# A change to a kernel

A Trainium2 kernel in Tile. Each change is traced through the code before it is run; then its result is given, and at the end why.

## The inputs

From the reference program:

~~~python
D_MODEL = 1024
BATCH = 1
SEQ = 256
DEPTH = 1
CTX_LEN = 256
GRID_W = 64
N_RET_HEADS = 4
RET_QK_DIM = 256
RET_V_DIM = 512
RET_CHUNK = 128
N_MLA_HEADS = 8
MLA_Q_RANK = 384
MLA_KV_RANK = 256
MLA_QK_NOPE = 128
MLA_QK_ROPE = 64
MLA_V_DIM = 128
Q_BLOCK = 128
N_EXPERTS = 32
TOP_K = 4
D_FF_EXPERT = D_MODEL
SWIGLU_LIMIT = 7.0
SWIGLU_ALPHA = 1.702
MOE_BLOCK = 128
ROPE_BASE = 10000.0
EPS = 1e-6
IN_COLS = (2 * N_RET_HEADS * RET_QK_DIM + 2 * N_RET_HEADS * RET_V_DIM
           + MLA_Q_RANK + MLA_KV_RANK + MLA_QK_ROPE + 2 * D_MODEL)
kernel_name = 'hybrid_retention_mla_moe_dit_block'
~~~

The reference program's inputs, by name, type and shape:

~~~text
x: float32 [1, 256, 1024]
c: float32 [1, 1024]
ctx: float32 [1, 256, 1024]
c_ctx: float32 [1024]
norm1_g: float32 [1, 1024]
norm2_g: float32 [1, 1024]
ada_w: float32 [1, 1024, 6144]
ada_b: float32 [1, 6144]
w_in: float32 [1, 1024, 8896]
ret_decay_fwd: float32 [1, 4]
ret_decay_bwd: float32 [1, 4]
mla_q_norm_g: float32 [1, 384]
mla_w_uq: float32 [1, 384, 1536]
mla_kv_norm_g: float32 [1, 256]
mla_w_ukv: float32 [1, 256, 2048]
w_branch_ret: float32 [1, 2048, 1024]
w_branch_mla: float32 [1, 1024, 1024]
w_out: float32 [1, 1024, 1024]
router_w: float32 [1, 1024, 32]
router_b: float32 [1, 32]
exp_w_gu: float32 [1, 32, 1024, 2048]
exp_b_gu: float32 [1, 32, 2048]
exp_w_down: float32 [1, 32, 1024, 1024]
exp_b_down: float32 [1, 32, 1024]
final_norm_g: float32 [1024]
~~~

## The kernel

This version passes the check below. Parts that the changes do not touch are left out, as marked.

~~~python
import math
from contextlib import ExitStack
import numpy as np
import concourse.bass as bass
import concourse.tile as tile
from concourse import mybir
from concourse._compat import with_exitstack
F32 = mybir.dt.float32
F32R = mybir.dt.float32r
BF = mybir.dt.bfloat16
I32 = mybir.dt.int32
AF = mybir.ActivationFunctionType
OP = mybir.AluOpType
AX = mybir.AxisListType
PSUM = bass.MemoryType.PSUM
D = 1024
T = 256
TA = 512
KD = D // 128
RH = 4
MH = 8
E = 32
CAP = 64
EG = 2
NBLK = T // CAP
RINGS = 3, 1, 4, 1
# ... lines 27 to 51 left out
def hybrid_block(ctx: ExitStack, tc: tile.TileContext, A, out, dbg=None):
    nc = tc.nc
    dbg = dbg or {}
    def enter(stack, name, bufs=1, **kw):
        return stack.enter_context(tc.tile_pool(name=name, bufs=bufs, **kw))
# ... lines 57 to 68 left out
    def pt_(shape=(128, 512), name="ps"):
        return psum[0].tile(list(shape), F32, name=name, bufs={"ps": 8 if len(psum) == 1 else 2, "gu": 2, "sum": 1}[name])
# ... lines 71 to 74 left out
    accp = enter(ctx, "accp", side="right")
    firsts = ExitStack()
    first = [enter(firsts, f"first{i}", side="right", reuse_waits="tile") for i in range(2)]
# ... lines 78 to 89 left out
    x0 = sp.tile([128, 4, D], F32, name="x0")
# ... lines 91 to 110 left out
    ident = cst.tile([128, 128], F32, name="ident")
    nc.vector.tensor_scalar(ident, jp, 0.0, None, op0=OP.is_equal)
# ... lines 113 to 116 left out
    one32 = cst.tile([128, E], F32, name="one32")
    nc.vector.memset(one32, 1.0)
    magic = cst.tile([128, 8], I32, name="magic")
    nc.vector.memset(magic, 0x5f3759df)
    slot = cst.tile([128, CAP], F32, name="slot")
    nc.gpsimd.iota(slot, pattern=[[1, CAP]], base=0, channel_multiplier=0,
                   allow_small_or_imprecise_dtypes=True)
    def transpose(dst, src):
        n = src.shape[0]
        nc.tensor.transpose(dst, src, ident[:n, :n])
    def rsqrt(p, ss, n, mul, name="rs_y"):
        v = p.tile([128, n], F32, name="rs_v")
        w = p.tile([128, n], F32, name="rs_w")
        y = p.tile([128, n], F32, name=name)
        t = p.tile([128, n], F32, name="rs_t")
        b = p.tile([128, n], I32, name="rs_b")
        nc.vector.tensor_scalar(v, ss, mul, EPS, op0=OP.mult, op1=OP.add)
        nc.vector.tensor_scalar(b, v.bitcast(I32), 1, None, op0=OP.logical_shift_right)
        nc.vector.tensor_scalar(w, v, -0.5, None, op0=OP.mult)
        nc.vector.tensor_tensor(y.bitcast(I32), magic[:, :n], b, op=OP.subtract)
        for _ in range(3):
            if n > 2:
                nc.vector.tensor_tensor(t, y, y, op=OP.mult)
                nc.vector.tensor_tensor(t, t, w, op=OP.mult)
                nc.vector.scalar_tensor_tensor(y, t, 1.5, y, op0=OP.add, op1=OP.mult)
                continue
            for i in range(n):
                c = slice(i, i + 1)
                nc.vector.scalar_tensor_tensor(t[:, c], y[:, c], w[:, c], y[:, c], op0=OP.mult, op1=OP.mult)
            for i in range(n):
                c = slice(i, i + 1)
                nc.vector.scalar_tensor_tensor(y[:, c], t[:, c], 1.5, y[:, c], op0=OP.add, op1=OP.mult)
        return y
# ... lines 150 to 153 left out
    rp = pt_()
# ... lines 155 to 164 left out
    def gain_cols():
        rp = pt_()
# ... lines 167 to 171 left out
        bp = pt_((128, 4, 16))
        for j in range(4):
            transpose(bp[:, j, 0:12], adab[:, 128 * j:128 * j + 128])
        for h in range(2):
            s = slice(4 * h, 4 * h + 4)
# ... lines 177 to 180 left out
    ada = fk.tile([128, 2, 2048], F32, name="ada")
# ... lines 182 to 184 left out
    def step(fn, spec=None):
        steps.append((spec, fn))
    def run_steps():
# ... lines 188 to 194 left out
        at = [0]
# ... lines 196 to 207 left out
        for spec, fn in steps:
# ... lines 209 to 213 left out
            if fn is None:
                continue
            if spec is None:
# ... lines 217 to 239 left out
    def split(src, n):
        wp.append(wp.pop(0))
        both = wp[-1].tile([128, 2, 1024], F32R, name="ws")
        hi, lo = both[:, 0], both[:, 1]
        nc.scalar.activation(hi[:, :n], src, AF.Copy)
        nc.vector.tensor_tensor(lo[:, :n], src, hi[:, :n].bitcast(F32), op=OP.subtract)
        return hi, lo
    def split_ps(hi, lo, ps):
        nc.scalar.activation(hi, ps, AF.Copy)
        nc.vector.tensor_tensor(lo, ps, hi.bitcast(F32), op=OP.subtract)
    def mm3(ps, a, b, start, stop):
        nc.tensor.matmul(ps, a[0], b[0], start=start, stop=False, skip_group_check=True)
        nc.tensor.matmul(ps, a[0], b[1], start=False, stop=False, skip_group_check=True)
        nc.tensor.matmul(ps, a[1], b[0], start=False, stop=stop, skip_group_check=True)
    B = {}
    def bank(*names, shape=(128, 512)):
        for n in names:
            B[n] = pt_(shape)
    sel = sp.tile([128, 2], F32, name="sel")
    def ada_begin():
        bank("ap0")
        nc.vector.tensor_reduce(sel, ident.rearrange("p (g r) -> p r g", g=4)[:, 0:2], axis=AX.X, op=OP.add)
    early = {}
    def early_tile(n):
        if n % 2 == 0:
            if n // 2 < 2:
                early[n // 2] = first[n // 2].tile([128, 2, 1024], F32, name="w")
            else:
                early[2] = accp.tile([128, 2, 2, D], F32, name="w")[:, 0]
        return early[n // 2][:, n % 2]
    def ada_quarter(q, k2s):
        for k2 in k2s:
            def f(w, k2=k2):
                for k in range(2):
                    kk = 2 * k2 + k
                    g = kk % 4
                    nc.tensor.matmul(B["ap0"][32 * g:32 * g + 32], sT[:, kk], w[:, 512 * k:512 * k + 512],
                                     start=(kk < 4), stop=(kk >= 4), skip_group_check=True)
            step(f, (A["ada_w"][0], 256 * k2, 2, [(256 * q, 256), (1024 + 256 * q, 256)], True,
                     (lambda n=4 * q + k2: early_tile(n)) if 4 * q + k2 < 6 else None))
    def ada_out():
        ap0 = B["ap0"]
        nc.vector.tensor_copy(ada0[:, 0:256], ap0[:, 0:256])
        nc.scalar.activation(ada0[:, 256:512], ap0[:, 256:512], AF.Copy)
    def ada_mod(q):
        ps = pt_((128, 2, 2, 2))
        for c in range(4):
            nc.tensor.matmul(ps[:, c // 2, c % 2], ada0[:, 128 * c:128 * c + 128], sel, start=True, stop=True)
        ks = slice(2 * q, 2 * q + 2)
        g = mod1[:, 0, :, ks]
        nc.vector.tensor_tensor(mod1[:, 1, :, ks], ps[:, 0].rearrange("p k r -> p r k"),
                                bsc[:, 1, None, ks].to_broadcast([128, 2, 2]), op=OP.add)
        nc.vector.tensor_tensor(g, ps[:, 1].rearrange("p k r -> p r k"),
                                g1c[:, None, ks].to_broadcast([128, 2, 2]), op=OP.mult)
        nc.vector.tensor_tensor(g, g, bsc[:, 0, None, ks].to_broadcast([128, 2, 2]), op=OP.add)
    def ada_start():
        nc.gpsimd.memset(ada, 0.0)
        nc.gpsimd.dma_start(ada[0:1].rearrange("o q n -> o (q n)"), A["ada_b"][:, 2048:6144])
    ada_start()
    ada_todo = [(q, k, i) for q in range(2) for k in range(KD) for i in range(2)]
    def more_ada(n):
        for _ in range(n):
            q, k, i = ada_todo.pop(0)
            def f(w, q=q, k=k, i=i):
                a = ada[:, q, 1024 * i:1024 * i + 1024]
# ... lines 305 to 307 left out
    def norm_factors():
        ss = sp.tile([128, 4], F32, name="ss")
        for t in range(4):
            junk = sp.tile([128, D], F32, name="junk")
            nc.scalar.activation(junk, x0[:, t], AF.Square, accum_out=ss[:, t:t + 1])
        return rsqrt(sp, ss, 4, 1.0 / D)
    def norm_rows(r1):
        for t in range(4):
            xt = x0[:, t]
            if t % 2:
                nc.scalar.activation(xt, xt, AF.Copy, scale=r1[:, t:t + 1])
            else:
                nc.vector.tensor_scalar(xt, xt, r1[:, t:t + 1], None, op0=OP.mult)
    def xn_transposes(k2):
        for u in range(2):
            ps = pt_((128, 2, 256))
# ... lines 324 to 328 left out
            if u:
                nc.scalar.activation(dst, ps, AF.Copy)
# ... lines 331 to 334 left out
    def modulate(u, ks):
        for k in ks:
            s = slice(256 * u, 256 * u + 256)
            hf = sp.tile([128, 256], F32, name="hf", bufs=4)
# ... lines 339 to 348 left out
    def block(jobs, k2, ks, hi, lo):
        for k in ks:
            kk = 2 * k2 + k
            for name, cut, t, a, b, first in jobs:
                s = slice(128 * t, 128 * t + 128)
                mm3(cut(B[name]), (hh[:, kk, s], hl[:, kk, s]), (hi[:, k, a:b], lo[:, k, a:b]),
                    start=(kk == 0 and first), stop=(kk == KD - 1))
    def whole(p):
        return p
    def filler(c0, names, done):
        got = {}
        def piece(kk):
            k = kk % 2
            def f(*w):
# ... lines 363 to 367 left out
                for t, n in enumerate(names):
                    s = slice(128 * t, 128 * t + 128)
# ... lines 370 to 378 left out
    def matmul2(names, wname, r0, c0, src, k0, first, last):
        def f(hi, lo):
            ah, al = src()
            for t in range(2):
                s = slice(128 * t, 128 * t + 128)
                for k in range(2):
                    mm3(B[names[t]], (ah[:, k0 + k, s], al[:, k0 + k, s]), (hi[:, k], lo[:, k]),
                        start=(first and k == 0), stop=(last and k == 1))
# ... lines 387 to 436 left out
        step(lambda q=q: block(cq_jobs, q, range(2), *got["cq"]))
# ... lines 438 to 442 left out
        step(lambda q=q: block(kv_jobs, q, range(1), *got["kv"]))
        ada_quarter(q + 1, range(2, 4))
        step(ada_out)
        step(lambda q=q: block(kv_jobs[:2], q, range(1, 2), *got["kv"]))
        step(lambda q=q: begin(q + 1))
        step(lambda q=q: block(kv_jobs[2:], q, range(1, 2), *got["kv"]))
    step(lambda: ahead.__setitem__(0, AHEAD))
    M, R = {}, {}
    def open_mla():
# ... lines 452 to 459 left out
        M["mT"] = [p.tile([128, MH, T], F32R, name="w") for p in first]
# ... lines 461 to 464 left out
        accs = accp.tile([128, 2, 2, D], F32, name="w")
# ... lines 466 to 468 left out
    def t2k(shape):
        turn[0] += 1
        if turn[0] % 6 < 2:
            return M["mp2"].tile(list(shape), F32, name="t2k", bufs=2)
# ... lines 473 to 479 left out
    def cq_norm():
# ... lines 481 to 484 left out
        for t in range(2):
            junk = t2k([128, 512])
            nc.scalar.activation(junk[:, :384], B[PCQ[t]][:, :384], AF.Square, accum_out=sq[:, t:t + 1])
        rq = rsqrt(mp, sq, 2, 1.0 / 384)
# ... lines 489 to 493 left out
    def cq_rows():
        cqh, cql = M["cq"]
        for t in range(2):
            ps = pt_((128, 3, 128))
# ... lines 498 to 500 left out
            nc.vector.tensor_tensor(f, ps, qgc[:, :, None].to_broadcast([128, 3, 128]), op=OP.mult)
            s = slice(128 * t, 128 * t + 128)
            split_ps(cqh[:, :, s], cql[:, :, s], f)
    def ckv_norm():
# ... lines 505 to 507 left out
        for t in range(4):
            junk = t2k([128, 512])
            nc.scalar.activation(junk[:, :256], B[PKV[t]][:, :256], AF.Square, accum_out=sk[:, t:t + 1])
        rk = rsqrt(mp, sk, 4, 1.0 / 256)
        M["n"] = []
        rows = mp.tile([128, 4, 256], F32, name="pth")
        for t in range(4):
# ... lines 515 to 517 left out
            else:
                nc.scalar.activation(n, B[PKV[t]][:, :256], AF.Copy, scale=rk[:, t:t + 1])
# ... lines 520 to 536 left out
    def ckv_rows():
        ckh, ckl = M["ck"]
        for u in range(2):
            ps = pt_((128, 2, 256))
# ... lines 541 to 543 left out
            s = slice(256 * u, 256 * u + 256)
            for k in range(2):
                nc.scalar.activation(ckh[:, k, s], ps[:, k], AF.Copy, scale=kvgc[:, k:k + 1])
                nc.vector.scalar_tensor_tensor(ckl[:, k, s], ps[:, k], kvgc[:, k:k + 1], ckh[:, k, s].bitcast(F32),
                                               op0=OP.mult, op1=OP.subtract)
    def kr_rows():
        ps = pt_()
        for t in range(4):
            transpose(ps[:, 128 * t:128 * t + 128], M["kr"][:, t].rearrange("p a b -> p (a b)"))
        nc.scalar.activation(M["krh"], ps, AF.Copy)
# ... lines 554 to 566 left out
    def q_up(quad, kks):
# ... lines 568 to 581 left out
        for k in kks:
            def f(hi, lo, k=k):
# ... lines 584 to 587 left out
                for p in range(2):
                    for i in range(2):
                        s = slice(192 * (2 * p + i), 192 * (2 * p + i) + 128)
                        mm3(B["pq%d" % p][:, i], (hi[:, 0, s], lo[:, 0, s]), (cqh[:, k], cql[:, k]),
                            start=(i + k == 0), stop=(k == 2))
                for t in range(2):
                    s = slice(128 * t, 128 * t + 128)
# ... lines 595 to 607 left out
    def q_rot(pair):
        ps = pt_((128, 4, 128))
# ... lines 610 to 612 left out
        nc.scalar.activation(qr, ps, AF.Copy)
        nc.vector.tensor_tensor(qr[64:128], ps[64:128], qr[64:128].bitcast(F32), op=OP.subtract)
        M["qr"] = qr
    def kv_up(pair):
        def f(*wkv):
            ckh, ckl = M["ck"]
            kn = []
            for i in range(2):
                pk = pt_()
                for k in range(2):
                    s = slice(256 * i, 256 * i + 128)
# ... lines 624 to 628 left out
            for u in range(2):
                pv = pt_((128, 2, 2, 128))
                for j in range(2):
                    t = 2 * u + j
                    s = slice(128 * t, 128 * t + 128)
# ... lines 634 to 636 left out
                us = slice(2 * u, 2 * u + 2)
# ... lines 638 to 640 left out
    def scores(pair):
        qnh, qnl = M["q", pair]
        M["pe"] = {}
        for t in range(2):
            s = slice(128 * t, 128 * t + 128)
            pss = [pt_(), pt_()]
            for i in range(2):
                mm3(pss[i], (qnh[:, i, s], qnl[:, i, s]), M["kn"][i], start=True, stop=False)
            for i in range(2):
                q = M["qr"][:, 2 * t + i]
                nc.tensor.matmul(pss[i], q, M["krh"], start=False, stop=False, skip_group_check=True)
                nc.tensor.matmul(pss[i], q, M["krl"], start=False, stop=True, skip_group_check=True)
            for i in range(2):
                psc = pss[i]
                st = M["mp2"].tile([128, 4], F32, name="smx", bufs=4)
                nc.vector.tensor_reduce(st[:, 0:1], psc, axis=AX.X, op=OP.max)
                nc.vector.tensor_scalar(st[:, 1:2], st[:, 0:1], -MLA_SCALE, None, op0=OP.mult)
                pe = t2k([128, TA])
                nc.scalar.activation(pe, psc, AF.Exp, bias=st[:, 1:2], scale=MLA_SCALE, accum_out=st[:, 2:3])
# ... lines 660 to 663 left out
    def attend_rows():
        pts = M["pts"] = [[M["mp"].tile([128, 4, 256], F32R, name=n) for n in ("pth", "ptl")],
               [M["mp2"].tile([128, 4, 256], F32R, name="kn") for _ in range(2)]]
        for i in range(2):
            for t in range(2):
                ps = pt_((128, 4, 128))
                for j in range(4):
                    transpose(ps[:, j], M["pe"][t, i][0][:, 128 * j:128 * j + 128])
                s = slice(128 * t, 128 * t + 128)
                split_ps(pts[i][0][:, :, s], pts[i][1][:, :, s], ps)
    def attend(pair):
        mTh, mTl = M["mT"]
        pts = M["pts"]
        for i in range(2):
            head = 2 * pair + i
            po = pt_()
# ... lines 680 to 708 left out
        step(lambda pair=pair: scores(pair))
# ... lines 710 to 719 left out
        step(lambda pair=pair: attend(pair))
# ... lines 721 to 746 left out
    def branch_mla_out(c):
        cs = slice(512 * c, 512 * c + 512)
        for t in range(2):
            a = M["acc"][:, t, cs]
# ... lines 751 to 757 left out
        step(lambda c=c: branch_mla_out(c))
    ret, ret_early = ExitStack(), ExitStack()
    rows_pool = ExitStack()
    def open_ret():
# ... lines 762 to 766 left out
        tabr = first[1].tile([128, 2048], F32, name="w")
# ... lines 768 to 775 left out
        R["ht"] = [htp.tile([128, 4, D], F32R, name=n) for n in ("hth", "htl")]
    def rows_back(ks, alone=False):
        for k in ks:
            for dst, srct in zip(R["ht"], (hh, hl)):
                ps = pt_((128, 4, 128))
                for t in range(4):
                    transpose(ps[:, t], srct[:, k, 128 * t:128 * t + 128].bitcast(F32))
                if srct is hh or alone:
                    nc.scalar.activation(dst[:, :, 128 * k:128 * k + 128], ps, AF.Copy)
                else:
                    nc.vector.tensor_copy(dst[:, :, 128 * k:128 * k + 128], ps)
    def r_rows():
        rh = R["qp"].tile([128, 4, 256], F32R, name="ath")
        rl = R["qp"].tile([128, 4, 256], F32R, name="atl")
        for t in range(2):
            ps = pt_((128, 4, 128))
            for j in range(4):
                transpose(ps[:, j], R["r"][t][:, 128 * j:128 * j + 128])
            s = slice(128 * t, 128 * t + 128)
            split_ps(rh[:, :, s], rl[:, :, s], ps)
        R["rr"] = rh, rl
    def branch(h, c, done, before=None):
# ... lines 798 to 808 left out
    def add_branch(h):
        def f(c, t, dst, ps):
            if h == 0:
                nc.scalar.activation(dst, ps, AF.Copy)
# ... lines 813 to 828 left out
    def rotate():
        R["ra"] = []
        for t in range(2):
# ... lines 832 to 836 left out
            nc.vector.tensor_tensor(ra, f.rearrange("p (q n) -> p q n", q=2),
                                    R["cos"][:, t][:, None].to_broadcast([128, 2, 256]), op=OP.mult)
            for i in range(2):
                nc.vector.tensor_tensor(rb[:, :, :, i], f5[:, :, :, 1 - i],
                                        s4[:, :, i][:, None].to_broadcast([128, 2, 2, 64]), op=OP.mult)
# ... lines 842 to 844 left out
        nc.scalar.activation(kc, B["ck"], AF.Copy)
        R["kc"] = kc
    def qk_rows():
        both = first[0].tile([128, 2, 4, 256], F32R, name="w")
        qkT = [both[:, i] for i in range(2)]
        kcT = [R["qe2"].tile([128, 2, 256], F32R, name=n) for n in ("gth", "gtl")]
        for t in range(2):
            ps = pt_((128, 4, 128))
            for j in range(4):
                transpose(ps[:, j], R["ra"][t].rearrange("p q n -> p (q n)")[:, 128 * j:128 * j + 128])
            s = slice(128 * t, 128 * t + 128)
            split_ps(qkT[0][:, :, s], qkT[1][:, :, s], ps)
        ps = pt_((128, 2, 256))
# ... lines 858 to 862 left out
    def ret_scores():
# ... lines 864 to 866 left out
        for u in range(2):
            pss = pt_((128, 2, 256))
            for j in range(2):
                s = slice(128 * j, 128 * j + 128)
# ... lines 871 to 874 left out
            us = slice(2 * u, 2 * u + 2)
# ... lines 876 to 878 left out
    def against_rows(q):
        ath, atl = R["at"]
        hth, htl = R["ht"]
        pgt = pt_((128, 2, 256))
        for i in range(2):
            ds_ = slice(256 * q + 128 * i, 256 * q + 128 * i + 128)
# ... lines 885 to 893 left out
    def ret_norm(h):
        so = R["qe"].tile([128, 2], F32, name="so")
        for t in range(2):
            junk = R["qe2"].tile([128, 512], F32, name="tg")
            nc.scalar.activation(junk, B[("po0", "po1")[t]], AF.Square, accum_out=so[:, t:t + 1])
        ro = rsqrt(R["qe"], so, 2, 1.0 / 512)
# ... lines 900 to 982 left out
        step(lambda h=h: ret_norm(h))
    def merge(c, t, dst, ps):
        m = M["acc"][:, t, 512 * c:512 * c + 512]
        nc.vector.scalar_tensor_tensor(dst, dst, 1.0, ps, op0=OP.add, op1=OP.mult)
# ... lines 987 to 994 left out
    def add_ring(n, order=None, others=(), **kw):
        new = [enter(ctx, f"ring{len(slots) + i}", reuse_waits="tile", **kw) for i in range(n)] + list(others)
        slots.extend(new[i] for i in order or range(len(new)))
        for _ in new:
            fetch()
    def load_gu(wgu, j):
        w = wtile()
        nc.sync.dma_start(w, wgu[256 * j:256 * j + 256].rearrange("(p r) n -> p (r n)", r=2))
        return w
    def load_down(wdn, j):
        w = wtile()
        nc.sync.dma_start(w, wdn[512 * j:512 * j + 512].rearrange("(p r) n -> p (r n)", r=4))
        return w
    def in_parts(src, j, nr, n):
        w = wtile()
        rows = src[128 * nr * j:128 * nr * j + 128 * nr].rearrange("(p r) n -> p r n", r=nr)
        for r in range(nr):
            nc.sync.dma_start(w[:, n * r:n * r + n], rows[:, r])
        return w
    fetched = []
    todo = [(f, A[name][0, e], i) for e in range(E)
            for f, name, n in ((load_gu, "exp_w_gu", 4), (load_down, "exp_w_down", 2)) for i in range(n)]
    todo[-6:] = [((lambda s, j: in_parts(s, j, 2, 2048)) if f is load_gu else (lambda s, j: in_parts(s, j, 4, 1024)), src, i)
                 for f, src, i in todo[-6:]]
    def fetch():
        f, src, i = todo.pop(0)
        fetched.append(f(src, i))
    def take(f, src, i):
        if src is not None:
            return f(src, i)
        if not fetched:
            fetch()
        return fetched.pop(0)
    nring = [0]
    def wtile():
        r = slots[nring[0] % len(slots)]
        nring[0] += 1
        return r.tile([128, 4096], F32, name="w")
    O = {}
    tmps = ExitStack()
    def open_ring():
        hps.close()
        firsts.close()
        add_ring(RINGS[0], side="right")
    def open_late():
        rows_pool.close()
        late = O["late"] = enter(ctx, "late", side="right", reuse_waits="tile")
        O["x"] = late.tile([128, 2, D], F32, name="x")
        nc.gpsimd.dma_start(O["x"], A["x"].rearrange("o (t p) d -> p (o t) d", p=128))
        O["rw"] = late.tile([128, KD, E], F32, name="ct")
        nc.gpsimd.dma_start(O["rw"].rearrange("p (j r) e -> p j r e", r=2),
                            A["router_w"][0].rearrange("(j p r) e -> p j r e", p=128, r=2))
        O["rbias"] = late.tile([128, E], F32, name="rbias")
        src = A["router_b"]
        nc.gpsimd.dma_start(O["rbias"], bass.AP(tensor=src.tensor, offset=src.offset, ap=[[0, 128], [1, E]]))
        O["gate2"] = late.tile([128, 512], F32, name="gate2")
        O["mod2"] = late.tile([128, 2, KD], F32, name="mod2")
        O["gate1"] = [late.tile([128, 512], F32, name="xg", bufs=3) for _ in range(2)]
    def close_early():
        ret_early.close()
        add_ring(RINGS[1], side="right")
        halves.append(enter(ctx, "halves", side="right", reuse_waits="tile"))
        both = halves[0].tile([128, 2, 2, KD // 2, T], F32R, name="w")
        for q in range(2):
            O["m", q] = both[:, q, 0], both[:, q, 1]
    halves = []
    def open_out():
        ret.close()
        dump("merged", M["acc"])
        O["tmp"] = enter(tmps, "tmp", side="right", reuse_waits="tile")
    def gates():
        mod2 = O["mod2"]
        rows = pt_()
        for g, part in enumerate((ada[:, 1, 0:512], ada[:, 1, 512:1024], ada[:, 0, 1024:1536], ada[:, 0, 1536:2048])):
            nc.tensor.matmul(rows[32 * g:32 * g + 32], one32, part, start=True, stop=True)
        row = O["late"].tile([128, 512], F32, name="xg", bufs=3)
        nc.scalar.activation(row, rows, AF.Copy)
        for i in range(2):
            ps = pt_()
            nc.tensor.matmul(ps, one32[:, 0:1].to_broadcast([128, 128]), ada[:, 0, 512 * i:512 * i + 512],
                             start=True, stop=True)
            nc.scalar.activation(O["gate1"][i], ps, AF.Copy)
        ps = pt_()
        for i in range(2):
            nc.tensor.matmul(ps[64 * i:64 * i + 64], one32[:, 0:1].to_broadcast([128, 64]),
                             ada[:, 1, 1024 + 512 * i:1536 + 512 * i], start=True, stop=True)
        nc.scalar.activation(O["gate2"], ps, AF.Copy)
        pc = pt_((128, 4, 4, 32))
        for c in range(4):
            transpose(pc[:, c].rearrange("p a b -> p (a b)"), pairs(row, 2)[:, c // 2, c % 2])
        for g in range(2):
            nc.vector.scalar_tensor_tensor(mod2[:, 0, 4 * g:4 * g + 4], pc[:, :, g, 0], 1.0, g2c[:, 4 * g:4 * g + 4],
                                           op0=OP.add, op1=OP.mult)
            nc.vector.tensor_copy(mod2[:, 1, 4 * g:4 * g + 4], pc[:, :, 2 + g, 0])
    def router_weights():
        mod2, rw, rbias = O["mod2"], O["rw"], O["rbias"]
        ps = pt_()
        for k in range(KD):
            nc.tensor.matmul(ps[:, :E], mod2[:, 1, k:k + 1].to_broadcast([128, 128]), rw[:, k],
                             start=(k == 0), stop=(k == KD - 1))
        nc.vector.tensor_tensor(rbias, rbias, ps[:, :E], op=OP.add)
        nc.vector.tensor_tensor(rw, rw, mod2[:, 0][:, :, None].to_broadcast([128, KD, E]), op=OP.mult)
    def merged_rows(q):
        mh, ml = O["m", q]
        for k2 in range(2):
            ps = pt_((128, 2, 256))
            for i in range(2):
                k = 4 * q + 2 * k2 + i
                for t in range(2):
                    transpose(ps[:, i, 128 * t:128 * t + 128], M["acc"][:, t, 128 * k:128 * k + 128])
            o = slice(2 * k2, 2 * k2 + 2)
            nc.scalar.activation(mh[:, o], ps, AF.Copy, scale=0.5)
            nc.vector.scalar_tensor_tensor(ml[:, o], ps, 0.5, mh[:, o].bitcast(F32), op0=OP.mult, op1=OP.subtract)
    def w_out(q, c):
        for k2 in range(2 * q, 2 * q + 2):
            matmul2((("y00", "y01"), ("y10", "y11"))[c], "w_out", 256 * k2, 512 * c, lambda: O["m", q],
                    2 * (k2 - 2 * q), k2 == 0, k2 == 3)
    def residual(c):
        x = O["x"]
        cs = slice(512 * c, 512 * c + 512)
        if c == 0:
            O["ty"] = O["late"].tile([128, 512], F32, name="xg", bufs=3)
        for t in range(2):
            ty = O["ty"]
            nc.vector.tensor_tensor(ty, B[("y%d0" % c, "y%d1" % c)[t]], O["gate1"][c], op=OP.mult)
            nc.vector.tensor_tensor(x[:, t, cs], x[:, t, cs], ty, op=OP.add)
    def load_bdn():
        O["bdn"] = O["late"].tile([128, 512], F32, name="xg", bufs=3)
        for h in range(2):
            nc.scalar.dma_start(O["bdn"][64 * h:64 * h + E], A["exp_b_down"][0, :, 512 * h:512 * h + 512])
    def x2_rows(c):
        x, tmp = O["x"], O["tmp"]
        cs = slice(512 * c, 512 * c + 512)
        if c == 0:
            O["s2"] = O["late"].tile([128, 2, 2], F32, name="s2")
            bank("lg", shape=(128, 2, E))
        def square(t):
            junk = tmp.tile([128, 512], F32, name="jk")
            nc.scalar.activation(junk, x[:, t, cs], AF.Square, accum_out=O["s2"][:, t, c:c + 1])
        def turned(t):
            ps = pt_((128, 4, 128))
            for j in range(4):
                transpose(ps[:, j], pairs(x[:, t, cs], 2)[:, j // 2, j % 2])
            dst = O["x2T", c, t] = tmp.tile([128, 4, 128], F32, name="x2T", bufs=4)
            nc.scalar.activation(dst, ps, AF.Copy)
        for t in range(2):
            for f in (square, turned) if c else (turned, square):
                f(t)
            if c:
                router(0, (t,))
    def router(c, ts=range(2)):
        for t in ts:
            for j in range(4):
                nc.tensor.matmul(B["lg"][:, t], O["x2T", c, t][:, j], O["rw"][:, 4 * c + j],
                                 start=(c + t + j == 0), stop=(c == 1 and j == 3), skip_group_check=True)
    step(open_out)
# ... lines 1151 to 1157 stand in the diff
    step(load_bdn)
    matmul2(("y10", "y11"), "w_out", 512, 512, lambda: O["m", 1], 0, False, False)
    step(lambda: x2_rows(0))
    matmul2(("y10", "y11"), "w_out", 768, 512, lambda: O["m", 1], 2, False, True)
    step(lambda: residual(1))
    step(lambda: x2_rows(1))
    step(lambda: bank("spare"))
    keep_clock(CLK[5])
# ... lines 1166 to 1172 stand in the diff
        shp = [128, 2, ne, CAP]
        nc.vector.tensor_tensor(oh[:, :, :ne], pos[:, :, :, None].to_broadcast(shp),
                                slot[:, None, None, :].to_broadcast(shp), op=OP.is_equal)
    s2s = late.tile([128, 2], F32, name="s2s")
    nc.vector.tensor_reduce(s2s, O["s2"], axis=AX.X, op=OP.add)
    r2 = rsqrt(late, s2s, 2, 1.0 / D, "r2")
    lgt = tmp.tile([128, 2, E], F32, name="lgt")
    for t in range(2):
        nc.vector.scalar_tensor_tensor(lgt[:, t], B["lg"][:, t], r2[:, t:t + 1], rbias, op0=OP.mult, op1=OP.add)
    dump("lgt", lgt)
    r2s = late.tile([128, 2, 2], F32R, name="r2s")
    nc.scalar.activation(r2s[:, 0], r2, AF.Copy)
    nc.gpsimd.tensor_tensor(r2s[:, 1], r2, r2s[:, 0].bitcast(F32), op=OP.subtract)
    banks.close()
    psum.insert(0, enter(ctx, "psum2", space=PSUM, reuse_waits="tile"))
    total = pt_((128, 2, D), "sum")
    bank("spare")
    def gu_bias(pick_row):
        g_, u_ = pt_(name="gu"), pt_(name="gu")
        halves = [(g_, 0, 0), (g_, 1, 512), (u_, 0, 1024), (u_, 1, 1536)]
        for ps, h, c in halves:
            nc.tensor.matmul(ps[64 * h:64 * h + 64], pick_row(c // 512).to_broadcast([128, CAP]), bgu,
                             start=True, stop=False, skip_group_check=True)
        return halves
    def row_of(e):
        return lambda q: ident[:, 32 * q + e:32 * q + e + 1]
    begun = [gu_bias(row_of(0))]
    keep_warm(CLK[6])
    m8 = tmp.tile([128, 2, 8], F32, name="m8")
    sel = tmp.tile([128, 2, E], F32, name="sel")
    selb = tmp.tile([128, 2, E], BF, name="selb")
    eq = tmp.tile([128, 2, E], F32, name="eq")
    cum = tmp.tile([128, 2, E], F32, name="cum")
    above = tmp.tile([128, 2], F32, name="above")
    for t in range(2):
        nc.vector.max(m8[:, t], lgt[:, t])
    v4 = m8[:, :, 3:4].to_broadcast([128, 2, E])
    nc.vector.tensor_tensor(sel, lgt, v4, op=OP.is_gt)
    nc.vector.tensor_tensor(eq, lgt, v4, op=OP.is_equal)
    nc.vector.tensor_reduce(above, sel, axis=AX.X, op=OP.add)
    for t in range(2):
        nc.vector.tensor_tensor_scan(cum[:, t], one32, eq[:, t], above[:, t:t + 1], op0=OP.mult, op1=OP.add)
    nc.vector.scalar_tensor_tensor(eq, cum, 4.0, eq, op0=OP.is_le, op1=OP.mult)
    nc.vector.tensor_tensor(selb, sel, eq, op=OP.add)
    pp = pt_((128, 3, E))
    nc.tensor.matmul(pp[:, 0], upper, selb[:, 0], start=True, stop=True)
    nc.tensor.matmul(pp[:, 1], ones, selb[:, 0], start=True, stop=False)
    nc.tensor.matmul(pp[:, 1], upper, selb[:, 1], start=False, stop=True)
    nc.tensor.matmul(pp[:, 2], ones, selb[:, 0], start=True, stop=False)
    nc.tensor.matmul(pp[:, 2], ones, selb[:, 1], start=False, stop=True)
    keep_warm(CLK[7])
    posm = late.tile([128, 2, E], F32, name="posm")
    nc.vector.scalar_tensor_tensor(posm, pp[:, 0:2], 1.0, selb, op0=OP.add, op1=OP.mult)
    nc.vector.tensor_scalar(posm, posm, -1.0, None, op0=OP.add)
    big = late.tile([128, 1], F32, name="big")
    nc.vector.tensor_reduce(big, pp[:, 2], axis=AX.X, op=OP.max)
    bigi = late.tile([128, 1], I32, name="bigi")
    nc.vector.tensor_copy(bigi, big)
    def oh_tile():
        return late.tile([128, 2, EG, CAP], F32R, name="oh", bufs=2)
    oh0 = oh_tile()
    one_hot(oh0, posm[:, :, 0:EG], EG)
    gt1 = late.tile([128, 2, E], F32, name="gate")
    zs = tmp.tile([128, 2], F32, name="zs")
    negm = tmp.tile([128, 2], F32, name="negm")
    ex = tmp.tile([128, 2, E], F32, name="ex")
# ... lines 1239 to 1242 left out
    nc.vector.tensor_reduce(zs, ex, axis=AX.X, op=OP.add)
    nc.vector.reciprocal(zs, zs)
    nc.vector.tensor_tensor(gt1, ex, zs[:, :, None].to_broadcast([128, 2, E]), op=OP.mult)
    dump("gate", gt1)
    tmps.close()
    xp = enter(ctx, "xp", side="right", reuse_waits="tile")
    xp2 = enter(ctx, "xp2", 2, side="right", reuse_waits="tile")
    add_ring(RINGS[3], side="right")
    def slot_scale(oh, ne):
        w = ne * CAP
        ps = pt_()
        for t in range(2):
            for i in range(2):
                nc.tensor.matmul(ps[:, :w], r2s[:, i, t:t + 1].to_broadcast([128, 128]),
                                 oh[:, t, :ne].rearrange("p e s -> p (e s)"), start=(t + i == 0), stop=(t + i == 2))
        rb = xp.tile([128, EG * CAP], F32, name="rb")
        nc.scalar.activation(rb[:, :w], ps[:, :w], AF.Copy)
        return rb
    def gather(oh, rb, xg, k4, ne):
        w = ne * CAP
        ps = pt_((128, 4, EG * CAP))
        for t in range(2):
            rhs = oh[:, t, :ne].rearrange("p e s -> p (e s)").bitcast(F32)
            for i in range(4):
                k = 4 * k4 + i
                nc.tensor.matmul(ps[:, i, :w], pairs(x[:, t], 4)[:, k // 2, k % 2], rhs,
                                 start=(t + i == 0), stop=(t == 1), skip_group_check=True)
        n = xg[:, :, :w]
        nc.vector.tensor_tensor(n, ps[:, :, :w], rb[:, None, :w].to_broadcast([128, 4, w]), op=OP.mult)
        for i in range(4):
            k = 4 * k4 + i
            if i % 2:
                nc.scalar.activation(xg[:, i, :w], xg[:, i, :w], AF.Identity, scale=mod2[:, 0, k:k + 1],
                                     bias=mod2[:, 1, k:k + 1])
            else:
                nc.vector.tensor_scalar(xg[:, i, :w], xg[:, i, :w], mod2[:, 0, k:k + 1], mod2[:, 1, k:k + 1],
                                        op0=OP.mult, op1=OP.add)
    def xg_tile():
        return late.tile([128, 4, EG * CAP], F32, name="xg", bufs=3)
    def slot_rows(oh, i, g):
        ct = late.tile([128, T], F32R, name="ct")
        gs = late.tile([128, 1], F32, name="gs")
        ps = pt_()
        for t in range(2):
            for h in range(2):
                o = oh[:, t, i].bitcast(F32)
                nc.tensor.matmul(ps[64 * h:64 * h + 64, 128 * t:128 * t + 128], o, ident,
                                 start=(t == 0), stop=True, skip_group_check=True)
                nc.tensor.matmul(ps[64 * h:64 * h + 64, T:T + 1], o, g[:, t], start=False, stop=(t == 1),
                                 skip_group_check=True)
# ... lines 1293 to 1304 stand in the diff
        for k in range(KD):
            if mid and k == MID:
                mid()
            if k % 2 == 0:
                w = take(load_gu, wgu, k // 2)
            for ps, h, c in halves:
                c += 2048 * (k % 2)
                nc.tensor.matmul(ps[64 * h:64 * h + 64], xg[k // 4][:, k % 4, sl], w[:, c:c + 512],
                                 start=False, stop=(k == KD - 1), skip_group_check=True)
        ga = xp.tile([128, 512], F32, name="ga")
        up = xp.tile([128, 512], F32, name="up")
        nc.vector.tensor_scalar(ga, g_, LIMIT, None, op0=OP.min)
        nc.scalar.activation(g_, ga, AF.Tanh, scale=0.5 * ALPHA)
        nc.vector.tensor_scalar(up, u_, LIMIT, -LIMIT, op0=OP.min, op1=OP.max)
        nc.vector.scalar_tensor_tensor(up, up, 1.0, ga, op0=OP.add, op1=OP.mult)
        nc.vector.scalar_tensor_tensor(up, g_, 1.0, up, op0=OP.add, op1=OP.mult)
        return up
    def hidden(up, mid=None):
        ps = pt_((128, 4, 128))
        fours = up.rearrange("s (p r) -> s r p", r=4)
        for c in range(4):
            transpose(ps[:, c], fours[:, c])
        if mid:
            mid()
        hT = xp.tile([128, 4, 128], F32, name="ga")
        nc.scalar.activation(hT, ps, AF.Copy, scale=0.5)
        return [hT[:, f % 4, 64 * (f // 4):64 * (f // 4) + 64] for f in range(KD)]
    def down(wdn, up, gs, mid=None):
        hT = hidden(up, mid)
        py = pt_()
        for j in range(2):
            w = take(load_down, wdn, j)
            for r in range(4):
                f = 4 * j + r
                for h in range(2):
                    nc.tensor.matmul(py[64 * h:64 * h + 64], hT[f], w[:, 1024 * r + 512 * h:1024 * r + 512 * h + 512],
                                     start=(f == 0), stop=(f == KD - 1))
        return weigh(((slice(0, 512), py),), gs)
    def weigh(pys, gs):
        lo = xp.tile([128, 512], F32R, name="ga")
        hi = xp.tile([128, 512], F32R, name="up")
        for cs, py in pys:
            nc.vector.scalar_tensor_tensor(py, py, gs, gate2[:, cs], op0=OP.mult, op1=OP.mult)
            split_ps(hi[:, cs], lo[:, cs], py)
        return hi, lo
    def final_gain():
        row = late.tile([8, 128], F32, name="oh", bufs=2)
        nc.sync.dma_start(row, A["final_norm_g"].rearrange("(r n) -> r n", r=8))
        fg = [pt_(name="gu"), pt_(name="gu")]
        for r in range(8):
            nc.tensor.matmul(fg[r // 4][:, 128 * (r % 4):128 * (r % 4) + 128],
                             ident[0:8, r:r + 1].to_broadcast([8, 128]), row, start=True, stop=True)
        return fg
    oh = oh0
    rb = slot_scale(oh, EG)
    xg = [xg_tile() for _ in range(KD // 4)]
    for k4 in range(KD // 4):
        gather(oh, rb, xg[k4], k4, EG)
    bdn = O["bdn"]
    for h in range(2):
        r = slice(64 * h, 64 * h + E)
        nc.vector.tensor_tensor(bdn[r], bdn[r], gate2[r], op=OP.mult)
    inner.close()
    gT = late.tile([128, T], F32, name="ct")
    gate = xp.tile([128, 2, 4, E], F32, name="ga")
    for i in range(4):
        nc.gpsimd.tensor_copy(gate[:, :, i], gt1)
    def gate_rows():
        ps = pt_()
# ... lines 1374 to 1389 stand in the diff
                ohn = oh_tile()
                one_hot(ohn, posm[:, :, EG * g + EG:EG * g + 2 * EG], EG)
                xgn = []
                rbn = slot_scale(ohn, EG)
        def gather_next():
            if g + 1 < E // EG:
                xgn.append(xg_tile())
                gather(ohn, rbn, xgn[i], i, EG)
        if e:
            gather_next()
        if e + 1 == E:
            break
        ys = down(None, up, gs, lambda: begun.append(gu_bias(row_of(e + 1))))
        pending = (ys, ct)
        if e == 0:
# ... lines 1405 to 1414 stand in the diff
        for f, ps in zip(fg, final_gain()):
            nc.scalar.activation(f, ps, AF.Copy)
        return w[:, :2048].rearrange("p (t n) -> p t n", t=2), fg
    def store(t, h, xf):
        (nc.scalar if t else nc.sync).dma_start(out[0, 128 * t:128 * t + 128, 512 * h:512 * h + 512], xf)
    xf, fg = wide()
# ... lines 1421 to 1438 stand in the diff
        for f in range(4 * j, 4 * j + 4):
            for c in range(2):
                for h in range(2):
                    o = 1024 * (f % 4) + 512 * h + 256 * c
                    nc.tensor.matmul(pys[c][64 * h:64 * h + 64], hT[f], w[:, o:o + 256],
                                     start=(f == 0), stop=(f == KD - 1))
# ... lines 1445 to 1454 stand in the diff
        store(1, h, xf[:, 1, hs])
        nc.vector.scalar_tensor_tensor(xf[:, 0, hs], total[:, 0, hs], r3[:, 0:1], fg[h], op0=OP.mult, op1=OP.mult)
        store(0, h, xf[:, 0, hs])
    order.close()
    most = nc.values_load(bigi[0:1, 0:1], min_val=0, max_val=T)
    def overflow(b):
        with tc.If(most > b * CAP):
            with tc.For_i(0, E) as e:
                pc1 = xp2.tile([128, 2, 1], F32, name="pc1")
                gc1 = xp2.tile([128, 2, 1], F32, name="gc1")
                es1 = xp2.tile([128, 4], F32, name="es1")
                nc.vector.tensor_scalar(pc1, posm[:, :, bass.ds(e, 1)], float(-b * CAP), None, op0=OP.add)
                nc.vector.tensor_copy(gc1, gt1[:, :, bass.ds(e, 1)])
                for q in range(4):
                    nc.vector.tensor_copy(es1[:, q:q + 1], ident[:, 32 * q:32 * q + 32][:, bass.ds(e, 1)])
                oh = oh_tile()
                one_hot(oh, pc1, 1)
                rb = slot_scale(oh, 1)
                xg = [xg_tile() for _ in range(KD // 4)]
                for k4 in range(KD // 4):
                    gather(oh, rb, xg[k4], k4, 1)
                ct, gs = slot_rows(oh, 0, gc1)
                up = gate_up(A["exp_w_gu"][0, bass.ds(e, 1)].rearrange("o k n -> (o k) n"), gu_bias(lambda q: es1[:, q:q + 1]), xg, 0)
                ys = down(A["exp_w_down"][0, bass.ds(e, 1)].rearrange("o k n -> (o k) n"), up, gs)
                combine(ys, ct)
# ... lines 1480 to 1491 stand in the diff
                        hs = slice(512 * h, 512 * h + 512)
                        nc.vector.scalar_tensor_tensor(xf[:, t, hs], total[:, t, hs], r3[:, t:t + 1], fg[h],
                                                       op0=OP.mult, op1=OP.mult)
                        store(t, h, xf[:, t, hs])
    overflow(1)
_INS = ['x', 'c', 'ctx', 'c_ctx', 'norm1_g', 'norm2_g', 'ada_w', 'ada_b', 'w_in', 'ret_decay_fwd', 'ret_decay_bwd',
        'mla_q_norm_g', 'mla_w_uq', 'mla_kv_norm_g', 'mla_w_ukv', 'w_branch_ret', 'w_branch_mla', 'w_out',
        'router_w', 'router_b', 'exp_w_gu', 'exp_b_gu', 'exp_w_down', 'exp_b_down', 'final_norm_g']
def kernel(**inputs):
    import concourse.bacc as _bacc
    from concourse.bass_utils import run_bass_kernel_spmd as _run
    nc = _bacc.Bacc("TRN2", target_bir_lowering=False, num_devices=1)
    arrays, aps = {}, {}
    for name in _INS + ["tables"]:
        a = rope_tables() if name == "tables" else np.ascontiguousarray(inputs[name])
        arrays[f"in_{name}_dram"] = a
        aps[name] = nc.dram_tensor(f"in_{name}_dram", a.shape, mybir.dt.from_np(a.dtype), kind="ExternalInput").ap()
    out = nc.dram_tensor("out_0_dram", (1, T, D), F32, kind="ExternalOutput").ap()
    with tile.TileContext(nc) as tc:
        hybrid_block(tc, aps, out)
    r = _run(nc, [arrays], core_ids=[0])
    return r.results[0]["out_0_dram"]
~~~

## The check

Each version is built for the chip and then run in the instruction-level simulator with its race detector on. The run must end, and the outputs must be finite and agree with the reference within bounds. A version can fail by a data race, a semaphore race, a deadlock, NaN or inf, wrong values, a read of memory that it has not written, or a refusal by the build. The simulator fills memory that was never written with NaN and refuses most reads of bytes that still belong to an earlier tile. Tile gives a tile its slot at its first write; tiles of one tag take their slots in the order in which the code first writes them, while other ready work may be reordered; a deadlock over slots is found when the kernel is built. The race detector takes semaphore waits and drains, with what follows from them, as order. Queue order serves between TensorE's matmuls and transposes, except in the row-tile case below; on another engine it does not order a compute instruction's write after an earlier compute instruction's read, whatever the distance. It also counts as data races, when nothing orders them, two engines on one PSUM bank and 32-partition quadrant, reads included; two matmuls from different row tiles of one tiling mode into one bank and quadrant; and two Pool instructions in which different Q7 cores both read or both write the same 16 partitions, the cores being counted from each operand's start partition. A wait on an engine's compute instruction covers its earlier compute instructions. Most reads of SBUF or PSUM bytes last written under another tensor's name are refused, padding included.

## Change 1, to the kernel above

~~~diff
--- before.py
+++ after.py
@@ -1151,7 +1151,6 @@
     step(lambda: bank("y00", "y01", "y10", "y11"))
     w_out(0, 0)
     step(lambda: merged_rows(1))
-    step(lambda: add_ring(0, None, (accp,)))
     w_out(0, 1)
     w_out(1, 0)
     step(lambda: residual(0))
@@ -1166,7 +1165,7 @@
     step(lambda: router(1))
     run_steps()
     front.close()
-    add_ring(RINGS[2], (0, 2, 1, 3, 4), halves)
+    add_ring(RINGS[2], (0, 4, 2, 1, 3, 5), (accp, *halves))
     late, tmp, x, gate2, mod2, rw, rbias = (O[n] for n in ("late", "tmp", "x", "gate2", "mod2", "rw", "rbias"))
     dump("x2", x)
     def one_hot(oh, pos, ne):
@@ -1293,12 +1292,12 @@
         nc.scalar.activation(ct, ps[:, :T], AF.Copy)
         nc.vector.tensor_copy(gs, ps[:, T:T + 1])
         return ct, gs
-    def combine(ys, ct, n=CAP):
+    def combine(ys, ct, n=CAP, first=False):
         for t in range(2):
             for part in ys:
                 for h in range(2):
                     nc.tensor.matmul(total[:, t, 512 * h:512 * h + 512], ct[64 * h:64 * h + n, 128 * t:128 * t + 128],
-                                     part[64 * h:64 * h + n], start=False, stop=(part is ys[-1]), skip_group_check=True)
+                                     part[64 * h:64 * h + n], start=first, stop=(part is ys[-1]), skip_group_check=True)
     def gate_up(wgu, halves, xg, i, mid=None):
         sl = slice(CAP * i, CAP * i + CAP)
         g_, u_ = halves[0][0], halves[2][0]
@@ -1374,16 +1373,17 @@
         for t in range(2):
             transpose(ps[:, 128 * t:128 * t + 128], gate[:, t].rearrange("p a s -> p (a s)"))
         nc.scalar.activation(gT, ps[:, :T], AF.Copy)
-        for t in range(2):
-            for h in range(2):
-                hs = slice(512 * h, 512 * h + 512)
-                nc.tensor.matmul(total[:, t, hs], ident, x[:, t, hs], start=True, stop=False, skip_group_check=True)
+    def add_tokens(t, h):
+        hs = slice(512 * h, 512 * h + 512)
+        nc.tensor.matmul(total[:, t, hs], ident, x[:, t, hs], start=False, stop=True, skip_group_check=True)
     for e in range(E):
         g, i = divmod(e, EG)
         up = gate_up(None, begun.pop(), xg, i,
                      (lambda: combine(*pending)) if e else gate_rows)
+        if E - 8 <= e < E - 4:
+            add_tokens(*divmod(e - E + 8, 2))
         if e == 0:
-            combine((bdn,), gT, E)
+            combine((bdn,), gT, E, True)
         ct, gs = slot_rows(oh, i, gt1[:, :, e:e + 1])
         if i == 0:
             if g + 1 < E // EG:
@@ -1405,10 +1405,20 @@
             gather_next()
         if i == EG - 1 and g + 1 < E // EG:
             oh, xg = ohn, xgn
-    def last_factor(s3):
+    s3 = late.tile([128, 2], F32, name="s3")
+    bn = late.tile([128, 2, 6], F32, name="bn")
+    def square(c):
+        cs = slice(512 * c, 512 * c + 512)
+        junk = late.tile([128, 512], F32, name="xg", bufs=3)
+        nc.scalar.activation(junk, total[:, 0, cs], AF.Square, accum_out=s3[:, c:c + 1])
+        nc.vector.bn_stats(bn[:, c], total[:, 1, cs])
+    def last_factor():
+        mv = late.tile([128, 2], F32, name="mv")
         s3s = late.tile([128, 2], F32, name="s3s")
-        nc.vector.tensor_reduce(s3s, s3, axis=AX.X, op=OP.add)
-        return rsqrt(late, s3s, 2, 1.0 / D)
+        nc.vector.bn_aggr(mv, bn.rearrange("p c n -> p (c n)"))
+        nc.vector.scalar_tensor_tensor(s3s[:, 1:2], mv[:, 0:1], mv[:, 0:1], mv[:, 1:2], op0=OP.mult, op1=OP.add)
+        nc.vector.tensor_scalar(s3s[:, 0:1], s3[:, 0:1], s3[:, 1:2], 1.0 / D, op0=OP.add, op1=OP.mult)
+        return rsqrt(late, s3s, 2, 1.0)
     def wide():
         w = wtile()
         fg = [w[:, 2048 + 512 * h:2560 + 512 * h] for h in range(2)]
@@ -1421,18 +1431,15 @@
     bank("spare")
     keep_warm(CLK[8])
     hT = hidden(up, lambda: keep_warm(CLK[9]))
-    s3 = late.tile([128, 2, 2], F32, name="s3")
     def add_product(c):
         cs = slice(256 * c, 256 * c + 256)
         for t in range(2):
-            a = total[:, t].rearrange("p (h n) -> p h n", h=2)[:, :, cs]
             for part in ys:
                 for h in range(2):
-                    nc.tensor.matmul(a[:, h], ct[64 * h:64 * h + 64, 128 * t:128 * t + 128],
+                    o = 512 * h + 256 * c
+                    nc.tensor.matmul(total[:, t, o:o + 256], ct[64 * h:64 * h + 64, 128 * t:128 * t + 128],
                                      part[64 * h:64 * h + 64, cs], start=False, stop=(part is ys[1]),
                                      skip_group_check=True)
-            junk = late.tile([128, 2, 256], F32, name="xg", bufs=3)
-            nc.scalar.activation(junk, a, AF.Square, accum_out=s3[:, t, c:c + 1])
     pys = [pt_((128, 256)) for _ in range(2)]
     for j in range(2):
         w = take(load_down, None, j)
@@ -1445,10 +1452,12 @@
     ys = weigh([(slice(256 * c, 256 * c + 256), pys[c]) for c in range(2)], gs)
     for c in range(2):
         add_product(c)
+    for c in range(2):
+        square(c)
     for h in range(2):
         hs = slice(512 * h, 512 * h + 512)
         nc.vector.tensor_tensor(xf[:, 1, hs], total[:, 1, hs], fg[h], op=OP.mult)
-    r3 = last_factor(s3)
+    r3 = last_factor()
     for h in range(2):
         hs = slice(512 * h, 512 * h + 512)
         nc.scalar.activation(xf[:, 1, hs], xf[:, 1, hs], AF.Copy, scale=r3[:, 1:2])
@@ -1480,12 +1489,9 @@
             if b + 1 < NBLK:
                 overflow(b + 1)
             if b == 1:
-                s3 = late.tile([128, 2, 2], F32, name="s3")
-                for t in range(2):
-                    for h in range(2):
-                        junk = late.tile([128, 512], F32, name="xg", bufs=3)
-                        nc.scalar.activation(junk, total[:, t, 512 * h:512 * h + 512], AF.Square, accum_out=s3[:, t, h:h + 1])
-                r3 = last_factor(s3)
+                for c in range(2):
+                    square(c)
+                r3 = last_factor()
                 xf, fg = wide()
                 for t in range(2):
                     for h in range(2):
~~~

### Trace

1. Hunks in order.
- H1 drops `add_ring(0, None, (accp,))`, so `accp` no longer joins `slots` during `w_out`.
- H2 adds `accp` in the later `add_ring`, order `(0, 4, 2, 1, 3, 5)`.
- H3 gives `combine` a `first` flag, used as `start` on PSUM tile `total` (tag "sum").
- H4 moves the `ident @ x` matmuls out of `gate_rows` into `add_tokens` (`start=False`), called for e = 24..27; the e = 0 `combine` gets `first=True`.
- H5 adds `s3` [128, 2], `bn` [128, 2, 6], `mv`, and `square(c)`, which reads `total` on ScalarE and VectorE; `last_factor` is rewritten.
- H6 removes the Square from `add_product` and rewrites the output slice.
- H7 calls `square(0)`, `square(1)` after both `add_product` calls.
- H8 uses `square` and `last_factor` in the overflow branch.

2. Ring (H1, H2). `RINGS[2]` is 4, so `new` = [r0, r1, r2, r3, accp, halves[0]], six entries. The order is a permutation of 0..5 and appends r0, accp, r2, r1, r3, halves[0]. Is the round robin in `wtile` consistent? Earlier rings give 3 + 1 = 4 slots and 4 fetches, so `nring` is 4. After the extension `len(slots)` is 10, and fetches 4..9 land on indices 4..9, one per new pool. `RINGS[3]` makes 11 slots and fetch 10 takes index 10. Fetch 11 wraps to index 0, whose tile is the oldest. Before the change the same count ran 5, 10, 11.

3. Does the fetch into `accp` overwrite live data? `accs` is [128, 2, 2, D] fp32, 16384 bytes, tag "w", the same size as the [128, 4096] ring tile. The line binding `M["acc"]` is left out. The printed readers of `M["acc"]` end with `merged_rows(1)`, which runs inside `run_steps()`, ahead of the new `add_ring`. The pool has `bufs=1`, so the load takes the slot only on release of the earlier "w" tile. The DMA into `accp` is now issued second of six on the sync queue, and it waits on TensorE transposes traced earlier, which closes no cycle.

4. Banks of `total`. It is [128, 2, 1024] fp32, 8 KiB per partition, four banks. Numbered relative to its start, bank = 2t + h. The PSUM budget is "ps" 2 + "gu" 2 + "sum" 4 = 8, untouched.

5. New first write (H3, H4). `combine((bdn,), gT, E, True)` has one part, so it issues four matmuls: (t, h) = (0,0), (0,1), (1,0), (1,1) into banks 0, 1, 2, 3, each 128 partitions by 512 columns with `start=True`. Can one start clear another group's bits? The Trainium skill, "PSUM — Partial Sum Buffer", says a first matmul clears the bits of only the bank holding its output, and here each bank gets exactly one. Nothing touches `total` earlier: `gate_rows` no longer does, and `combine(*pending)` first runs as `mid` at e = 1. All bytes of `total` are thus written at e = 0.

6. `add_tokens`. `E - 8 <= e < E - 4` gives e = 24, 25, 26, 27, and `divmod(e - 24, 2)` gives (0,0), (0,1), (1,0), (1,1). Each bank gets `x` once, adding on bits set since e = 0. `stop=True` in mid-group matches what each `combine` sets on its last part, and the flag leaves the bits alone. `x` lives in `late` under its own tag and has no printed writer after `residual`. The sum is unchanged apart from order of addition.

7. Do row tiles collide around `add_tokens`? It contracts over 128 rows (`ident`), the full array. `combine` uses rows 0..63 for banks 0 and 2, rows 64..127 for banks 1 and 3. At e = 24, `add_tokens(0,0)` writes bank 0 after a K=64 write from rows 0..63 and before the next one. The check counts different row tiles of one tiling mode; a 128-row matmul is another mode, so queue order serves. The e = 0 `combine` (K = 32, rows 0..31 or 64..95) keeps one row tile per bank.

8. `add_product`. Old slice: `a[:, h]` = columns 512h + 256c to +256. New: `o = 512 * h + 256 * c`, giving 0, 512 for c = 0 and 256, 768 for c = 1. Identical columns, and bank 2t + h is still fed from rows 64h only. The removed Square took along TensorE's wait on ScalarE before `add_product(1)`; that wait guarded only those reads.

9. `square(c)` in the main tail. c = 0: ScalarE reads bank 0, VectorE `bn_stats` reads bank 2. c = 1: ScalarE bank 1, VectorE bank 3. Then `tensor_tensor(xf[:, 1, hs], total[:, 1, hs], fg[h])` reads banks 2 and 3 on VectorE. Are two engines ever on one bank? ScalarE stays on 0 and 1, VectorE on 2 and 3, and both read after the matmuls through Tile's data waits. The final `scalar_tensor_tensor` reads `total[:, 0, hs]` on VectorE, banks 0 and 1, which ScalarE read. It takes `r3[:, 0:1]`, which derives from `tensor_scalar(s3s[:, 0:1], s3[:, 0:1], s3[:, 1:2], ...)`, and that waits on both Squares' `accum_out`. The collision is closed by that line.

10. Tag "xg" (3 slots). At e = 31 `xg` holds two tiles, last read in `gate_up(31)`; `gather_next` allocates none for g = 15. The tail now takes two junk tiles instead of four, each written once by ScalarE. In the overflow branch they follow the loop that owns the gathers.

11. Legality of the new ops. `bn_stats` has one PSUM input of [128, 512] fp32 and writes `bn[:, c]`, six values in SBUF. `bn_aggr` reads `bn` as [128, 12] into `mv` [128, 2]. The Trainium skill does not say what shapes these two take; the printed shapes agree with each other (one record of six per 512-column chunk, equal chunks). Both halves of `bn` are written under that name before `bn_aggr`. The scalar pointers `mv[:, 0:1]` and `s3[:, 1:2]` are fp32 [128, 1] starting at partition 0, like the other inputs.

12. Values. For t = 1, with `mv` = (mean, variance) over 1024 columns, mean × mean + variance is the mean square. For t = 0, (s3[0] + s3[1]) / 1024 is the mean square. `rsqrt(late, s3s, 2, 1.0)` then adds `EPS`, as the old `1.0 / D` form did. Column 0 serves t = 0 and column 1 serves t = 1, matching `r3[:, 0:1]` and `r3[:, 1:2]`. An unbiased variance would shift the factor by about 1/2048 only.

13. Overflow branch (H8). `s3` and `bn` are allocated once outside the `If` and rewritten inside, under the same names, after their main readers; `If` is scheduled as a unit. `mv` and `s3s` are fresh tiles of tags whose earlier tiles are finished. `combine(ys, ct)` keeps `first=False` and adds onto set bits. VectorE's reads of banks 0 and 1 again take `r3`. SBUF growth in `late` is a few dozen bytes per partition, and the moment of H2 opens the same four ring pools as before.

14. Weighing. No step led to a fault. The riskiest new access is the concurrent read of `total` by ScalarE and VectorE in `square`, separated by bank and closed for banks 0 and 1 by the `s3s[:, 0:1]` line. Next come `add_tokens` with `start=False`, closed by `combine((bdn,), gT, E, True)`, and a possible build objection to `bn_stats` or `bn_aggr`, which the printed lines do not show. The version is expected to pass.

Verdict before the run: it passes the check (chance of passing: 77 in 100).

### Result

The version passed the check. It also gave the right result on a Trainium2 chip.

## Why change 1 passed

A near version failed with a data race:

~~~text
PsumBankConflict: PSUM bank conflict (core 0): PE WRITE(sum_5286) and the earlier PE WRITE(sum_5286) both use PSUM bank 0, partitions 0-31, and nothing orders them: the earlier instruction is PE instruction #5877 and engine PE is only synchronized with PE instructions through #5874. PSUM collision: two Tensor Engine matmuls from different row tiles (stationary operands at SBUF partitions 0 and 64, tiling mode 64x128) write the same PSUM bank quadrant (partitions 0-127 and 0-127) without ordering. The PE array runs different row tiles of one tiling mode concurrently; on trn2 this is NRT error 1004 (PSUM_COLLISION) at 4 or more fp32 columns per matmul and silently wrong sums at 1-2 columns.
[cut]
~~~

From that version to this one (the hunks that bear on the fault; 4 others are left out):

~~~diff
--- before.py
+++ after.py
@@ -1444,9 +1437,8 @@
             for part in ys:
                 for h in range(2):
-                    o = 512 * c + 256 * h
+                    o = 512 * h + 256 * c
                     nc.tensor.matmul(total[:, t, o:o + 256], ct[64 * h:64 * h + 64, 128 * t:128 * t + 128],
                                      part[64 * h:64 * h + 64, cs], start=False, stop=(part is ys[1]),
                                      skip_group_check=True)
-        square(c)
     pys = [pt_((128, 256)) for _ in range(2)]
     for j in range(2):
~~~

The most fragile place is the output slice in `add_product`. Each h takes its stationary operand from `ct[64 * h:64 * h + 64, ...]`, so h = 0 and h = 1 are different row tiles. The check's rule, the message and the Trainium skill, "PSUM — Partial Sum Buffer", agree that such tiles must not write one bank and quadrant unordered; queue order does not serve.

The line `o = 512 * h + 256 * c` keeps them apart. A bank holds 512 fp32 columns, so h = 0 (o = 0, 256) writes bank 2t of `total` and h = 1 (o = 512, 768) writes bank 2t + 1. `combine` is protected the same way by `512 * h`.

The near version had `o = 512 * c + 256 * h`. For c = 0, t = 0 this gives o = 0 and 256, both in the first bank of `total`, from partitions 0 and 64. That fits the message: two PE writes of `sum_5286`, bank 0, tiling mode 64x128. The pair is likely these two matmuls. At 256 columns each, the message gives error 1004 on trn2 (not run).

With the passing layout, no bank is complete after one `add_product`, so `square(c)` stands after both calls.

The trace in hindsight. Step 8 decided it: it recomputed o as 0, 512, 256, 768 and tied bank 2t + h to rows 64h. Step 14 left that access out of its ranking, though it is where the near version broke.

Step 2 rested on left-out lines (the start of `slots`, the calls of `open_ring` and `close_early`), step 3 on the unprinted binding of `M["acc"]`. Steps 11 and 12 assumed the shapes of `bn_stats` and `bn_aggr` and the (mean, variance) layout of `mv`. The pass and the right result on the chip settle these doubts for the tested inputs; no message shows whether the overflow branch of step 13 ran.

To carry over. When the output columns of matmuls of one tiling mode whose stationary operands start at different partitions (here 0 and 64) are rewritten, compute the PSUM bank for every loop index and check that no bank and quadrant receives unordered writes from both row tiles.
